# A change to a kernel

A Trainium2 kernel in raw Bass. Each change is traced through the code before it is run; then its result is given, and at the end why.

## The inputs

From the reference program:

~~~python
D_MODEL = 1024
BATCH = 1
SEQ = 1024
DEPTH = 1
CHUNK = 64
Q_BLOCK = 128
HEAD_DIM = 64
N_HEADS_FOX = 8
N_HEADS_DSA = 8
IDX_HEADS = 8
IDX_DIM = 64
TOPK_MAX = 256
ROPE_THETA = 10000.0
N_GROUPS = 4
EXPERTS_PER_GROUP = 8
N_EXPERTS = N_GROUPS * EXPERTS_PER_GROUP
TOP_K_INNER = 2
D_EXPERT = 512
EPS = 1e-6
W_FOX = N_HEADS_FOX * HEAD_DIM
W_DSA = N_HEADS_DSA * HEAD_DIM
IN_SPLITS = (W_FOX, W_FOX, W_FOX, N_HEADS_FOX,
             W_DSA, HEAD_DIM, HEAD_DIM,
             IDX_HEADS * IDX_DIM, IDX_DIM, IDX_HEADS,
             D_MODEL, D_MODEL)
IN_COLS = 3 * W_FOX + N_HEADS_FOX + W_DSA + 2 * HEAD_DIM + IDX_HEADS * IDX_DIM + IDX_DIM + IDX_HEADS + 2 * D_MODEL
POOL_WINDOWS = (2, 4, 8, 16)
POOL_GROUPS = len(POOL_WINDOWS)
POOL_WIDTH = D_MODEL // 2
POOL_GROUP_DIM = POOL_WIDTH // POOL_GROUPS
RNN_WIDTH = D_MODEL
RNN_HEADS = 16
RNN_HEAD_DIM = RNN_WIDTH // RNN_HEADS
RNN_CONV = 4
LRU_C = 8.0
D_FF = 3 * D_MODEL
FFN_CONV = 3
PLE_DIM = 256
N_BRANCH = 2
def setup_inputs(seed=0):
    out = dict(first_inputs(seed))
    for name, value in second_inputs(seed + 1).items():
        if name != "x":
            out[name + "_2"] = value
    return out
def setup_inputs(seed=0):
    import zlib
    import numpy as np
    out = dict(_drawn_inputs(seed))
    spreads = {}
    factors = {'norm1_g': 4.293,
     'b_gate': 8.0,
     'qn_fox': 8.0,
     'kn_fox': 8.0,
     'qn_dsa': 8.0,
     'kn_dsa': 8.0,
     'router_b_grp': 33.189,
     'router_b_exp': 30.842,
     'b_rg_gates_2': 21.748,
     'ffn_conv_b_2': 5.176,
     'g_ple_gate_2': 8.0,
     'g_ple_post_2': 3.818,
     'norm2_g': 3.838,
     'g_mix_pre_2': 2.877,
     'g_mix_post_2': 3.319,
     'pool_scale_2': 3.786,
     'g_ffn_post_2': 3.512}
    for name, (base, spread) in spreads.items():
        noise = np.random.default_rng([zlib.crc32(name.encode()), seed]).standard_normal(out[name].shape)
        drawn = base * np.exp(spread * noise) if base else spread * noise
        out[name] = __import__('jax').numpy.asarray(drawn.astype(out[name].dtype))
    for name, factor in factors.items():
        out[name] = (out[name] * factor).astype(out[name].dtype)
    return out
~~~

## The kernel

This version passes the check below. Parts that the changes do not touch are left out, as marked.

~~~python
from contextlib import ExitStack
import numpy as np
import concourse.bass as bass
from concourse import mybir
F32 = mybir.dt.float32
F32R = mybir.dt.float32r
BF16 = mybir.dt.bfloat16
I32 = mybir.dt.int32
ACT = mybir.ActivationFunctionType
ALU = mybir.AluOpType
AX = mybir.AxisListType
ds = bass.ds
P = 128
D = 1024
T = 1024
KD = D // P
NB = T // P
HALF = 512
HD = 64
NH = 8
TOPK = 256
EPS = 1e-6
# ... lines 23 to 74 left out
N0 = {}
_at = 0
for _name, _n in ITEMS:
    N0[_name] = _at
# ... lines 79 to 83 left out
def program(nc, A, out):
    alloc = nc.alloc_sbuf_tensor_at
    sems, suffix = {}, ""
    def S(name):
        if name not in sems:
            sems[name] = nc.alloc_semaphore(name=name + suffix)
        return sems[name]
# ... lines 91 to 103 left out
    whi = alloc("whi", [P, 2, KD, P], F32R, offset=o_whi)
    wlo = alloc("wlo", [P, 2, KD, P], F32R, offset=o_wlo)
    Ah = alloc("Ah", [P, KD, T], F32R, offset=o_ah)
    Al = alloc("Al", [P, KD, T], F32R, offset=o_al)
    Bh = alloc("Bh", [P, KD, T], F32R, offset=o_bh)
    Bl = alloc("Bl", [P, KD, T], F32R, offset=o_bl)
    C = alloc("C", [P, KD, T], F32, offset=o_c)
    TT = alloc("TT", [P, 4, T], F32, offset=o_t)
# ... lines 112 to 117 left out
    meanD = small("meanD", [P, P])
# ... lines 119 to 126 left out
    eps = small("eps", [P, 1])
# ... lines 128 to 132 left out
    def vec(name, j=0, n=1):
        return VEC[:, VCOL[name] + j:VCOL[name] + j + n]
# ... lines 135 to 217 left out
    RG = alloc("RG", [P, KD, T], F32, offset=o_bh)
# ... lines 219 to 232 left out
    acc = [nc.alloc_psum_tensor(f"acc{i}", [P, T], F32) for i in range(2)]
    XX = nc.alloc_psum_tensor("XX", [P, T], F32)
    X = [XX[:, i * HALF:(i + 1) * HALF] for i in range(2)]
    Y = nc.alloc_psum_tensor("Y", [P, T], F32)
    dram = lambda name, shape, dt=F32: nc.dram_tensor(name, shape, dt).ap()
# ... lines 238 to 245 left out
    x3T = dram("x3T", [D, T])
    tiles = lambda t: t.rearrange("(m p) n -> p m n", p=P)
    w_land = [S("w_land0"), S("w_land1")]
    w_lo, w_used = S("w_lo"), S("w_used")
    acc_free = [S("acc_free0"), S("acc_free1")]
# ... lines 251 to 271 left out
    block = stage.enter_context(nc.Block())
    chains = {}
    def chain(e, name):
        if name not in chains:
            chains[name] = Chain(e, S(f"{name}_step"))
        chains[name].e = e
        return chains[name]
    taken = [0, 0]
    def take(r):
        taken[r] += 1
        return taken[r] - 1 or None
    def product_run(pe, n0, n, ih, il, k=KD, k0=0):
        with pe.Fori(0, n // 2) as i:
            for r in range(2):
                product(pe, n0 + 2 * i + r, r, ih, il, k, k0, free=i + taken[r])
        taken[0] += n // 2
        taken[1] += n // 2
    def load(sp, n, r, src, k=KD, m=P, first=False, part=0):
        if not first:
            sp.wait_ge(w_lo, n - 1)
        sp.dma_start(wraw[:, r, 0:k, part:part + m], src).then_inc(w_land[r], 16)
    def load_run(sp, n0, n, src_of, k=KD):
# ... lines 294 to 296 left out
    def split(pool, n, r, land, k=KD, m=P, first=False):
        ch = chain(pool, "pool")
        pool.wait_ge(w_land[r], land)
        if not first:
            pool.wait_ge(w_used, n - 1)
        ch(pool.tensor_tensor(whi[:, r, 0:k, 0:m], wraw[:, r, 0:k, 0:m], one[:, 0:1].unsqueeze(2).broadcast_to([P, k, m]),
                              ALU.mult))
        pool.tensor_tensor(wlo[:, r, 0:k, 0:m], wraw[:, r, 0:k, 0:m], whi[:, r, 0:k, 0:m].bitcast(F32),
                           ALU.subtract).then_inc(w_lo, 1)
    def split_run(pool, n0, n, k=KD):
        ch = chain(pool, "pool")
# ... lines 308 to 312 left out
    def product(pe, n, r, ih, il, k=KD, k0=0, m=P, free=None, ready=None, after=None, ahead=None):
        pe.wait_ge(w_lo, n + 1)
        if free is not None:
            pe.wait_ge(acc_free[r], free)
        for j in range(k):
            if ahead is not None:
                ahead(j)
            if ready is not None:
                pe.wait_ge(ready[0], ready[1] + j + 1)
# ... lines 322 to 329 left out
        last.then_inc(w_used, 1)
# ... lines 331 to 346 left out
    def _(pool):
        ch = chain(pool, "pool")
        for t, v in ((one, 1.0), (eps, EPS), (ident, 0.0), (identb, 0.0), (causb, 0.0), (strict, 1.0), (onesb, 1.0),
                     (meanD, 1.0 / D), (meanH, 0.0)):
            ch(pool.memset(t[:], v))
        ch(pool.memset(meanH[0:HD, 0:HD], 1.0 / HD))
        ch(pool.memset(meanH[HD:P, HD:P], 1.0 / HD))
        for t in (ident, identb):
            ch(pool.affine_select(out=t[:], in_=t[:], compare_op=ALU.not_equal, fill=1.0, base=0,
                                  pattern=[[-1, P]], channel_multiplier=1))
        ch(pool.affine_select(out=causb[:], in_=causb[:], compare_op=ALU.is_ge, fill=NEG, base=0,
                              pattern=[[-1, P]], channel_multiplier=1))
        ch(pool.affine_select(out=strict[:], in_=strict[:], compare_op=ALU.is_gt, fill=0.0, base=0,
                              pattern=[[1, P]], channel_multiplier=-1))
        pool.sem_inc(S("setup"), 1)
    @block.sync
    def _(sp):
# ... lines 364 to 381 left out
        for n in range(2):
            load(sp, n, n, W1[:, :, C_IQ + n * P:C_IQ + (n + 1) * P], first=True)
        sp.wait_ge(S("xT_done"), 8)
        sp.dma_start(tiles(x0T), C[:]).then_inc(S("x0T_st"), 16)
    @block.tensor
    def _(pe):
        pe.wait_ge(S("setup"), 1)
        pe.wait_ge(S("vec_in"), 16 * N_VEC)
        for t, n in enumerate(VROWS):
            last = pe.transpose(X[0][:, t * P:t * P + n], vrows[0:n, t, :], ident[0:n, 0:n])
        last.then_inc(S("setup"), 1)
        pe.wait_ge(S("x_in"), 16 * NB)
        for m in range(KD):
            free = take(m % 2)
            if free is not None:
                pe.wait_ge(acc_free[m % 2], free)
            for b in range(NB):
                last = pe.transpose(acc[m % 2][:, b * P:(b + 1) * P], xrows[:, b, m * P:(m + 1) * P], ident[:])
            last.then_inc(S("xT_ps"), 1)
    @block.scalar
    def _(act):
        ch = chain(act, "act")
        act.wait_ge(S("setup"), 3)
        ch(act.activation(cact[:, 0, :], vec("c", 0, 8), ACT.Sigmoid))
        act.sem_inc(S("setup"), 1)
        for m in range(KD):
            act.wait_ge(S("xT_ps"), m + 1)
            ch(act.activation(C[:, m, :], acc[m % 2][:], ACT.Copy))
            act.sem_inc(acc_free[m % 2], 1)
            act.sem_inc(S("xT_done"), 1)
    @block.vector
    def _(dve):
        ch = chain(dve, "dve")
        dve.wait_ge(S("setup"), 2)
        for t, n in enumerate(VROWS):
            ch(dve.tensor_copy(VEC[:, t * P:t * P + n], X[0][:, t * P:t * P + n]))
        dve.sem_inc(S("setup"), 1)
        dve.wait_ge(S("setup"), 4)
        ch(dve.tensor_tensor(cact[:, 1, :], cact[:, 0, :], vec("c", 0, 8), ALU.mult))
        for q in range(2):
            for k in range(KD):
                dve.wait_ge(S(f"m_land{k}"), 16 * (q + 1))
                ada_rows(dve, ch, TT[:, 2 + q, :], adaraw[:, k, :], k)
            dve.sem_inc(S("ada_sum"), 1)
        dve.wait_ge(S("ada_cols"), 2)
        ch(dve.tensor_tensor(MOD[:, 0:16], X[1][:, 0:16], vec("ada_b", 0, 16), ALU.add))
        ch(dve.scalar_tensor_tensor(gm[:, 0, :], MOD[:, 8:16], 1.0, vec("norm1_g", 0, 8), ALU.add, ALU.mult))
    LN_EXP = "natural_log_exp_and_others"
    def mean_square(tag, src, tmp, wait, summed=0, on_pe=False):
        @block.scalar
        def _(act):
            ch = chain(act, "act")
            act.preload_act_table_set(LN_EXP)
            for m in range(KD):
                wait(act, m)
                if m >= 2:
                    act.wait_ge(S(tag + "_sum"), m - 1)
                ch(act.activation(tmp[:, m % 2, :], src[:, m, :], ACT.Square))
                act.sem_inc(S(tag + "_sq"), 1)
            root(act, tag, tmp[:, 2, :], (tag + "_sum", KD) if on_pe else (tag + "_mean", 1))
        @block.tensor
        def _(pe):
            if not on_pe:
                pe.wait_ge(S(tag + "_sum"), KD)
            for m in range(KD if on_pe else 1):
                if on_pe:
                    pe.wait_ge(S(tag + "_sq"), m + 1)
                add_mean(pe, tmp[:, m % 2 if on_pe else 2, :], m == 0, m == KD - 1 or not on_pe,
                         tag + ("_sum" if on_pe else "_mean"))
        @block.vector
        def _(dve):
            ch = chain(dve, "dve")
            for m in range(KD if on_pe else summed, KD):
                dve.wait_ge(S(tag + "_sq"), m + 1)
                if m == 0:
                    ch(dve.tensor_copy(tmp[:, 2, :], tmp[:, 0, :]))
                else:
                    ch(dve.tensor_tensor(tmp[:, 2, :], tmp[:, 2, :], tmp[:, m % 2, :], ALU.add))
                dve.sem_inc(S(tag + "_sum"), 1)
            newton_step(dve, ch, tag, tmp[:, 2, :], tmp[:, 3, :])
    def add_mean(pe, squares, first, last, done):
        for h in range(2):
            ins = pe.matmul(Y[:, h * HALF:(h + 1) * HALF], meanD[:], squares[:, h * HALF:(h + 1) * HALF],
                            start=first, stop=last)
        ins.then_inc(S(done), 1)
    def root(act, tag, r, mean_done):
        ch = chain(act, "act")
        act.wait_ge(S(mean_done[0]), mean_done[1])
        ch(act.activation(r, Y[:], ACT.Ln, bias=eps[:]))
        ch(act.activation(r, r, ACT.Exp, scale=-0.5))
        act.sem_inc(S(tag + "_root"), 1)
    def newton_step(dve, ch, tag, r, t):
        dve.wait_ge(S(tag + "_root"), 1)
# ... lines 475 to 480 stand in the diff
        if dve is not None:
            dve.wait_ge(S(tag + "_hi"), m + 1)
            dve.scalar_tensor_tensor(Al[:, m, :], C[:, m, :], gain(m), Ah[:, m, :].bitcast(F32), ALU.mult, ALU.subtract)\
               .then_inc(S(tag + "_lo"), 1)
    def normed(tag, src, rstd, gain, shift, dh, dl, wait, keep=False):
        @block.vector
        def _(dve):
            ch = chain(dve, "dve")
            def scale(m):
                ch(dve.scalar_tensor_tensor(src[:, m, :], src[:, m, :], gain(m), rstd, ALU.mult, ALU.mult))
                dve.sem_inc(S(tag + "_scaled"), 1)
            def low(m):
                dve.wait_ge(S(tag + "_hi"), m + 1)
                if shift is None or keep:
                    low_part = dve.tensor_tensor(dl[:, m, :], src[:, m, :], dh[:, m, :].bitcast(F32), ALU.subtract)
                else:
                    low_part = dve.scalar_tensor_tensor(dl[:, m, :], src[:, m, :], shift(m), dh[:, m, :].bitcast(F32),
                                                        ALU.add, ALU.subtract)
                low_part.then_inc(S(tag + "_lo"), 1)
            wait(dve)
            scale(0)
            scale(1)
            for m in range(KD):
                if m + 2 < KD:
                    scale(m + 2)
                low(m)
        @block.scalar
        def _(act):
            for m in range(KD):
                act.wait_ge(S(tag + "_scaled"), m + 1)
                if keep:
                    chain(act, "act")(act.activation(src[:, m, :], src[:, m, :], ACT.Identity, bias=shift(m)))
                if shift is None or keep:
                    high_part = act.activation(dh[:, m, :], src[:, m, :], ACT.Copy)
                else:
                    high_part = act.activation(dh[:, m, :], src[:, m, :], ACT.Identity, bias=shift(m))
                high_part.then_inc(S(tag + "_hi"), 1)
    N1T = alloc("N1T", [P, 4, T], F32, offset=o_bh)
    mean_square("n1", C, N1T, lambda act, m: act.wait_ge(S("xT_done"), m + 1) if m else act.wait_ge(S("xT_ps"), 8),
                on_pe=True)
    @block.tensor
    def _(pe):
        for q in range(2):
            ada_columns(pe, TT[:, 2 + q, :], X[1][:, (1 - q) * 8:(1 - q) * 8 + 8], q + 1)
    def n1_wait(dve):
        dve.wait_ge(S("x0T_st"), 16)
    normed("n1", C, N1T[:, 2, :], lambda m: gm[:, 0, m:m + 1], lambda m: MOD[:, m:m + 1], Ah, Al, n1_wait)
# ... lines 528 to 531 left out
    def swap_halves(act, dst, src, done):
        for q in range(4):
            act.dma_start(dst[32 * q:32 * q + 32, :], src[32 * (q ^ 1):32 * (q ^ 1) + 32, :]).then_inc(done, 16)
# ... lines 535 to 539 left out
    half = lambda h: slice(HD * (h % 2), HD * (h % 2) + HD)
    G0, V0, Q0 = N0["gates"], N0["fv"], N0["qkd"]
    Q_TILES = (8, 9, 10, 11, 0, 4, 1, 5, 2, 6, 3, 7)
    two_banks = (Y, XX)
    index_units = [(j, b, e) for j in range(4) for b in range(2, NB) for e in range(2)]
    dot_pairs = [(j, b, c, min(HALF, SCW[b] - c)) for j in range(4) for b in range(2, NB) for c in range(0, SCW[b], HALF)]
# ... lines 546 to 550 left out
    DOTS_FROM = 4
    def dots_after(tile):
        first = max(0, 2 * (KD * tile - DOTS_FROM))
        return first, min(len(dot_pairs), 2 * (KD * (tile + 1) - DOTS_FROM))
    @block.sync
    def _(sp):
# ... lines 557 to 559 left out
        load(sp, 4, 0, W1[:, :, C_DK:C_DK + HD], m=HD, part=HD, first=True)
        load(sp, 5, 1, W1[:, :, C_DV:C_DV + HD], m=HD)
        load(sp, 5, 1, W1[:, :, C_IW:C_IW + 8], m=8, part=HD, first=True)
        load(sp, 5, 1, W1[:, :, C_FL:C_FL + 8], m=8, part=HD + 8, first=True)
# ... lines 564 to 583 left out
    def _(pool):
        for n in range(Q0 + 12):
            split(pool, n, n % 2, landed[n], m=HD + 16 if n == 5 else P, first=n < 2)
    @block.tensor
    def _(pe):
# ... lines 589 to 592 left out
        def mean_of(src, bank, done):
# ... lines 594 to 596 left out
            last.then_inc(S(done), 1)
# ... lines 598 to 656 left out
    def _(act):
        ch = chain(act, "act")
        def out_of(n, *parts):
            act.wait_ge(w_used, n + 1)
            for dst, src, func, kw in parts:
                ch(act.activation(dst, src, func, **kw))
            act.sem_inc(acc_free[n % 2], 1)
# ... lines 664 to 687 left out
        rows = Y[:].rearrange("p (b n) -> p b n", b=NB)
# ... lines 689 to 713 left out
        def gate(j):
            act.wait_ge(w_used, G0 + j + 1)
# ... lines 716 to 718 left out
            act.sem_inc(acc_free[j % 2], 1)
            act.sem_inc(S("gate_done"), 1)
        def count_above(i):
            act.wait_ge(S("mid"), i + 1)
            for b in BY_ACT:
                ch(act.activation(junk_act[:, 0:SCW[b]], SCb[b], ACT.Sign, bias=bs[:, 2, b - 2:b - 1],
                                  scale=-1.0, accum_out=bs[:, 3, b - 2:b - 1]))
# ... lines 726 to 781 left out
        ch = chain(dve, "dve")
# ... lines 783 to 804 left out
        z, e, l, t, fz, before = (FZ[:, k, :, :] for k in (0, 1, 2, 3, 4, 5))
# ... lines 806 to 906 left out
    def _(sp):
        sp.wait_ge(S("nF_st"), 16)
        sp.wait_ge(w_used, N0["qkd"] + 12)
# ... lines 910 to 924 left out
    def _(pe):
        def scores(u):
            kind, j, b = units[u]
            for e in range(2):
                pe.wait_ge(acc_free[e], take(e))
# ... lines 930 to 983 left out
    def _(dve):
        ch = chain(dve, "dve")
        def biased(s):
# ... lines 987 to 993 left out
            bias = nFb[(2 * j + s % 2) % 4][:, 0:w] if kind == "fox" else SCb[b]
            ch(dve.tensor_tensor_reduce(Pb[s % 6][:, 0:w], acc[s % 2][:, 0:w], bias, -SCALE, 3e38, ALU.add, ALU.min,
                                        nmax(s)))
            dve.sem_inc(acc_free[s % 2], 1)
# ... lines 998 to 1028 left out
    def _(act):
        ch = chain(act, "act")
# ... lines 1031 to 1035 left out
        def turned(s):
            if s >= 4:
                act.wait_ge(S("pv"), s // 2 - 1)
            for i, (c, n) in enumerate(groups[s]):
                g = g0[s] + i
                act.wait_ge(S("p_turned"), g + 1)
                act.activation(PT[s % 4][:, c:c + n, :], X[g % 2][:, 0:n * P].rearrange("p (a b) -> p a b", b=P),
                               ACT.Copy).then_inc(S("pt_ready"), 1)
        def out_of_bank(u):
# ... lines 1045 to 1048 left out
            act.activation(dst[:, j, cols], Y[:, cols], ACT.Copy).then_inc(S("o_out"), 1)
# ... lines 1050 to 1062 left out
        for j in range(8):
            src = OF if j < 4 else OD
            act.activation(Ah[:, j, :], src[:, j % 4, :], ACT.Copy).then_inc(S("o_hi"), 1)
    @block.vector
    def _(dve):
        ch = chain(dve, "dve")
        for j in range(8):
            dve.wait_ge(S("o_hi"), 8 if j == 4 else j + 1)
            src = OF if j < 4 else OD
            ch(dve.tensor_tensor(Al[:, j, :], src[:, j % 4, :], Ah[:, j, :].bitcast(F32), ALU.subtract))
            dve.sem_inc(S("o_lo"), 1)
    @block.sync
    def _(sp):
# ... lines 1076 to 1092 left out
        sp.dma_start(C[:], tiles(x0T)).then_inc(S("x0T_in"), 16)
        def x1_out(m):
# ... lines 1095 to 1097 left out
            sp.dma_start(x1T[m * P:(m + 1) * P, :], C[:, m, :]).then_inc(S("x1T_st"), 16)
# ... lines 1099 to 1108 left out
        for m in range(KD - 3, KD):
            x1_out(m)
            if m == KD - 2:
                sp.wait_ge(w_used, N0["wout"] + 8)
# ... lines 1113 to 1116 left out
    def _(pool):
        split_run(pool, N0["proj"], 16, k=4)
        split_run(pool, N0["wout"], 8)
# ... lines 1120 to 1158 left out
    def _(dve):
        ch = chain(dve, "dve")
        with dve.Fori(0, 4) as i:
            ch.enter(i, 8)
            for r in range(2):
                m = 2 * i + r
                dve.wait_ge(S(f"gate_in{r}"), i * 32 + 32)
                for g in range(2):
                    dve.wait_ge(w_used, 2 * m + N0["proj"] + g + 1)
                    ch(dve.tensor_tensor(TT[:, 2 * r + g, :], TT[:, 2 * r + g, :], acc[g][:], ALU.mult))
                    dve.sem_inc(acc_free[g], 1)
# ... lines 1170 to 1184 left out
        for m in range(KD):
            dve.wait_ge(w_used, N0["wout"] + m + 1)
            ch(dve.scalar_tensor_tensor(C[:, m, :], acc[m % 2][:], MOD[:, 16 + m:17 + m], C[:, m, :],
                                        ALU.mult, ALU.add))
            dve.sem_inc(acc_free[m % 2], 1)
# ... lines 1190 to 1201 left out
    def _(act):
        ch = chain(act, "act")
        with act.Fori(0, 4) as i:
            for r in range(2):
                m = 2 * i + r
                act.wait_ge(S("merge_sum"), m + 1)
                act.activation(row(Bh, m), TT[:, 2 * r, :], ACT.Copy).then_inc(S("merge_hi"), 1)
        def gained(m):
            act.wait_ge(S("n2_lo"), m + 1)
            act.wait_ge(S("x1T_st"), 16 * (m + 1))
            act.activation(C[:, m, :], C[:, m, :], ACT.Copy, scale=gain2(m)).then_inc(S("n2_gained"), 1)
        act.preload_act_table_set(LN_EXP)
        for m in range(KD):
            if m:
                gained(m - 1)
            if m == KD - 1:
                act.wait_ge(S("shift_row_ps"), 1)
                act.wait_ge(w_used, N0["wout"] + 8)
                act.activation(SHROW[:], XX[:], ACT.Copy).then_inc(S("shift_row"), 1)
# ... lines 1221 to 1224 left out
            act.activation(TT[:, m % 2, :], C[:, m, :], ACT.Square).then_inc(S("n2_sq"), 1)
# ... lines 1226 to 1228 left out
    def _(pe):
        def turn_block(b):
            pe.wait_ge(acc_free[b % 2], take(b % 2))
# ... lines 1232 to 1264 left out
    def _(act):
        ch = chain(act, "act")
        act.wait_ge(S("logits"), 1)
        ch(act.activation(rLT[:], Y[0:LOGITS, :], ACT.Copy))
        act.sem_inc(S("logits"), 1)
        act.wait_ge(S("n2_mean"), 1)
        ch(act.activation(root2, X[1][:, 0:NB], ACT.Ln, bias=eps[:]))
        ch(act.activation(root2, root2, ACT.Exp, scale=-0.5))
        act.sem_inc(S("n2_root"), 1)
        act.wait_ge(S("gaps"), 1)
        ch(act.activation(rGg[:], rGg[:], ACT.Exp))
        ch(act.activation(rS[:, 3, :], rS[:, 2, :], ACT.Exp))
        act.sem_inc(S("gap_exp"), 1)
        for b in range(NB):
            act.wait_ge(S("h2_row"), b + 1)
            act.dma_start(h2rows[b * P:(b + 1) * P, :], hrow[:, b, :]).then_inc(S("h2_st"), 16)
    @block.vector
    def _(dve):
        ch = chain(dve, "dve")
# ... lines 1284 to 1294 left out
        def scaled_row(b):
            dve.wait_ge(S("h2_turned"), b + 1)
            ch(dve.scalar_tensor_tensor(hrow[:, b, :], acc[b % 2][:], root2[:, b:b + 1], SHROW[:], ALU.mult, ALU.add))
            dve.sem_inc(acc_free[b % 2], 1)
# ... lines 1299 to 1306 left out
        top, first, gap, p2, norm, gw = (rS[:, k, :] for k in range(6))
# ... lines 1308 to 1330 left out
        number, taken_by, after, before = (rNt[:, k, :] for k in range(4))
# ... lines 1332 to 1394 left out
    def _(sp):
# ... lines 1396 to 1427 left out
        sp.dma_start(RG[:], tiles(x1T)).then_inc(S("x1T_in"), 16)
# ... lines 1429 to 1511 left out
    def _(act):
# ... lines 1513 to 1517 left out
        def rows_hi(s):
            act.wait_ge(S("x_turned"), s + 1)
            turned_rows(lambda k, src: act.activation(XTh[:, k, :], src, ACT.Copy).then_inc(S("x_hi"), 1))
        def high_up(s, q, first=False):
# ... lines 1522 to 1524 left out
            act.activation(mhi[:, q, :], mraw[:, q, :], ACT.Copy).then_inc(S("up_hi"), 1)
        def high_down(s, j):
            act.wait_ge(S(f"m_land{UPS + j}"), s * 16 + 16)
            act.wait_ge(S("down_used"), s * 4 + j + 1)
            act.activation(mhi[:, UPS + j, :], mraw[:, UPS + j, :], ACT.Copy).then_inc(S("down_hi"), 1)
        def result(s):
            act.wait_ge(S("down_used"), s * 4 + 8)
            act.wait_ge(S("ys_free"), s + 1)
            act.activation(YO[:], acc[1][:], ACT.Copy).then_inc(S("y_out"), 1)
        def slot(s, first=False, last=False):
# ... lines 1535 to 1538 left out
            act.activation(SG[:], acc[0][:, 0:FE], ACT.Silu).then_inc(S("silu"), 1)
# ... lines 1540 to 1545 left out
            act.activation(HTh[:], Y[:, 0:HALF].rearrange("p (m n) -> p m n", m=4), ACT.Copy).then_inc(S("h_hi"), 1)
# ... lines 1547 to 1553 left out
        slot(0, first=True)
        with act.Fori(1, end) as s:
            slot(s)
        slot(end, last=True)
# ... lines 1558 to 1561 left out
    def _(dve):
# ... lines 1563 to 1587 left out
        def slot(s, first=False, last=False):
# ... lines 1589 to 1592 left out
            dve.tensor_tensor(Hm[:], SG[:], acc[0][:, FE:], ALU.mult).then_inc(S("hidden"), 1)
# ... lines 1594 to 1602 left out
            dve.tensor_tensor(HTl[:], Y[:, 0:HALF].rearrange("p (m n) -> p m n", m=4), HTh[:].bitcast(F32),
                              ALU.subtract).then_inc(S("h_lo"), 1)
        end = last_slot(dve)
        slot(0, first=True)
        with dve.Fori(1, end) as s:
            slot(s)
        slot(end, last=True)
        place(end)
    def sum_rows(dve, b):
        ch = chain(dve, "dve")
# ... lines 1613 to 1618 left out
    def _(sp):
        sp.wait_ge(S("experts_done"), 1)
        for b in range(NB):
            sp.dma_start(G12[:, :, b, :], ys.rearrange("(k b p) n -> b p k n", k=2, p=P)[b]).then_inc(S(f"y_in{b}"), 16)
    @block.vector
    def _(dve):
        for b in range(3):
            sum_rows(dve, b)
    stage.close()
    lasting = [n for n in sems if n.startswith(("w_", "acc_free", "y_in")) or n in ("x1T_in", "y_sum", "act_step", "dve_step", "pool_step")]
# ... lines 1629 to 1632 left out
    block = stage.enter_context(nc.Block())
    turn_banks = (acc[1], XX)
    gain3 = lambda m: vec("g_mix_pre_2", m)
    def raw_out(act, g):
        act.wait_ge(w_used, N0["pool"] + g + 1)
        chain(act, "act")(act.activation(UP[:, g, :], acc[g % 2][:], ACT.Copy))
        act.sem_inc(acc_free[g % 2], 1)
        act.sem_inc(S("u_out"), 1)
    @block.sync
    def _(sp):
# ... lines 1643 to 1645 left out
        for m in range(KD):
            sp.wait_ge(S("x2_done"), m + 1)
            sp.dma_start(x2T[m * P:(m + 1) * P, :], C[:, m, :]).then_inc(S("x2T_st"), 16)
# ... lines 1649 to 1663 left out
    def _(pool):
        ch = chain(pool, "pool")
        for j in range(4):
            split(pool, N0["pool"] + j, j % 2, landed[N0["pool"] + j])
            if j == 1:
                pool.wait_ge(S("y_turned"), KD)
                ch(pool.memset(bdr[:], 0.0))
                pool.sem_inc(S("bd_zero"), 1)
        for name, n in (("rx", 8), ("g2", 16), ("rg", 4)):
            split_run(pool, N0[name], n)
        for g in range(4):
            for r in range(2):
                n = N0["pw_rg"] + 2 * g + r
                split(pool, n, r, landed[n], (1, KD)[r])
# ... lines 1678 to 1696 left out
    def _(act):
        ch = chain(act, "act")
        act.preload_act_table_set(LN_EXP)
        for m in range(KD):
            act.wait_ge(S("x2_done"), m + 1)
            split_rows("n3", m, act=act, gain=gain3)
        for m in range(KD):
            if m >= 2:
                act.wait_ge(S("n3_sum"), m - 1)
            act.activation(TT[:, m % 2, :], C[:, m, :], ACT.Square).then_inc(S("n3_sq"), 1)
        for g in range(2):
            raw_out(act, g)
        root(act, "n3", R3, ("n3_mean", 1))
        for g in range(2, 4):
            raw_out(act, g)
    @block.vector
    def _(dve):
        ch = chain(dve, "dve")
# ... lines 1715 to 1760 left out
    def _(act):
        ch = chain(act, "act")
# ... lines 1763 to 1795 left out
            act.sem_inc(S("mult"), 1)
# ... lines 1797 to 1804 left out
        for j in range(KD):
# ... lines 1806 to 1809 left out
            act.activation(Bh[:, j, :], C[:, j, :], ACT.Copy).then_inc(S("lru_hi"), 1)
            if j < 4:
                act.wait_ge(S("pooled"), j + 1)
                act.activation(Bl2[:, j, :], UP[:, j, :], ACT.Copy).then_inc(S("d_hi"), 1)
    @block.vector
    def _(dve):
        ch = chain(dve, "dve")
# ... lines 1817 to 1832 left out
        for j in range(8):
            r = j % 2
            dve.wait_ge(w_used, N0["rx"] + j + 1)
            x, u = C[:, j, :], TT[:, 2 + r, :]
            ch(dve.tensor_tensor(u, acc[r][:], R3, ALU.mult))
            dve.sem_inc(acc_free[r], 1)
# ... lines 1839 to 1854 left out
        def low(j):
# ... lines 1856 to 1860 left out
            ch(dve.tensor_tensor(Bh[:, 1, :], row(C, j), Bh[:, 0, :].bitcast(F32), ALU.subtract))
            dve.sem_inc(S("xc_lo"), 1)
        def gate_raw(j, r):
            dve.wait_ge(w_used, 2 * j + N0["g2"] + r + 1)
            dve.wait_ge(S(f"gates2_st{r}"), j * 16 + 16)
            ch(dve.tensor_tensor(TT[:, 2 + r, :], acc[r][:], R3, ALU.mult))
            dve.sem_inc(acc_free[r], 1)
            dve.sem_inc(S("gate_raw"), 1)
        def tile(j, last):
            gate_raw(j, 0)
            dve.wait_ge(S("ri"), j + 2)
            x = row(C, j)
# ... lines 1873 to 1878 left out
            ch(dve.tensor_tensor(IN_, IN_, LG, ALU.subtract))
# ... lines 1880 to 1896 left out
        for j in range(KD):
            g = j - 4
            if g >= 0:
                dve.wait_ge(w_used, N0["pw_rg"] + 2 * g + 1)
                ch(dve.tensor_scalar(TT[:, 2, :], acc[0][:], vec("pool_scale_2", g), None, ALU.mult))
                dve.sem_inc(acc_free[0], 1)
                ch(dve.tensor_copy(Bl[:, g, :], TT[:, 2, :]))
                ch(dve.tensor_tensor(Bl2[:, g, :], TT[:, 2, :], Bl[:, g, :].bitcast(F32), ALU.subtract))
# ... lines 1905 to 1907 left out
            dve.wait_ge(w_used, n + 1)
            ch(dve.tensor_tensor(u, acc[r][:], R3, ALU.mult))
            dve.sem_inc(acc_free[r], 1)
            dve.sem_inc(S("rg_raw"), 1)
            dve.wait_ge(S("rg_out"), j + 1)
            ch(dve.tensor_tensor(C[:, j, :], C[:, j, :], u, ALU.mult))
            dve.sem_inc(S("lru_out"), 1)
            dve.wait_ge(S("lru_hi"), j + 1)
            ch(dve.tensor_tensor(Cl[:, j, :], C[:, j, :], Bh[:, j, :].bitcast(F32), ALU.subtract))
            dve.sem_inc(S("lru_lo"), 1)
            if j < 4:
                pooled(j, POOL_WINDOWS[j])
                dve.wait_ge(S("d_hi"), j + 1)
                ch(dve.tensor_tensor(Bl[:, j, :], UP[:, j, :], Bl2[:, j, :].bitcast(F32), ALU.subtract))
                dve.sem_inc(S("d_lo"), 1)
    @block.sync
    def _(sp):
# ... lines 1925 to 1929 left out
                sp.dma_start(TT[:, 2 * r + g, :], gates2[ds(m * P + g * D, P), :]).then_inc(S(f"gate_in{r}"), 16)
        for m in range(2):
            weights(m)
        sp.wait_ge(S("lru_lo"), KD)
        for r in range(2):
            sp.wait_ge(S(f"gates2_st{r}"), 16 * 9)
        for m in range(2):
            gate_pair(m, m)
        with sp.Fori(1, 4) as i:
            for r in range(2):
                weights(2 * i + r)
                sp.wait_ge(S("merged"), 2 * i + r - 1)
                gate_pair(2 * i + r, r)
        load_run(sp, N0["wo"], 8, lambda m: WO[:, :, ds(m * P, P)])
        sp.wait_ge(w_used, N0["mix"] + 16)
        sp.wait_ge(S("x2T_st"), 16 * KD)
        sp.dma_start(RG[:], tiles(x2T)).then_inc(S("x2T_in"), 16)
    @block.gpsimd
    def _(pool):
        ch = chain(pool, "pool")
        with pool.Fori(0, 8) as i:
            ch.enter(i, 2)
            for r in range(2):
# ... lines 1953 to 1958 stand in the diff
        product(pe, N0["mix"], 0, Bl, Bl2, 4, free=take(0))
        product(pe, N0["mix"] + 1, 1, Bh, Cl, free=take(1), ready=(S("lru_lo"), 0))
        with pe.Fori(0, 7) as m:
            product(pe, 2 * m + N0["mix"] + 2, 0, Bl, Bl2, 4, free=m + taken[0])
            product(pe, 2 * m + N0["mix"] + 3, 1, Bh, Cl, free=m + taken[1])
        taken[0] += 7
# ... lines 1965 to 1971 stand in the diff
        with dve.Fori(0, 4) as i:
            ch.enter(i, 8)
            for r in range(2):
                m = 2 * i + r
                dve.wait_ge(S(f"gate_in{r}"), i * 32 + 32)
                for g in range(2):
                    dve.wait_ge(w_used, 2 * m + N0["mix"] + g + 1)
                    ch(dve.tensor_tensor(TT[:, 2 * r + g, :], TT[:, 2 * r + g, :], acc[g][:], ALU.mult))
                    dve.sem_inc(acc_free[g], 1)
                ch(dve.tensor_tensor(TT[:, 2 * r, :], TT[:, 2 * r, :], TT[:, 2 * r + 1, :], ALU.add))
                dve.sem_inc(S("merge_sum"), 1)
                dve.wait_ge(S("merge_hi"), m + 1)
                ch(dve.tensor_tensor(row(Al, m), TT[:, 2 * r, :], row(Ah, m).bitcast(F32), ALU.subtract))
                dve.sem_inc(S("merged"), 1)
            ch.leave(4)
    @block.scalar
    def _(act):
        ch = chain(act, "act")
        with act.Fori(0, 4) as i:
            for r in range(2):
# ... lines 1992 to 2044 stand in the diff
        n0 = N0[f"ffn{c}"]
        @block.sync
        def _(sp):
            with sp.Fori(0 if c else 1, 8) as j:
                for r in range(2):
                    load(sp, n0 + 2 * j + r, r, WUP[:, :, ds(j * P + (c * D + r * D_FF), P)])
            if c < CH - 1:
                load_run(sp, n0 + 16, 8, lambda m: WDN[:, c * KD:(c + 1) * KD, ds(m * P, P)])
            else:
                for m in range(KD):
                    load(sp, n0 + 16 + m, m % 2, WDN[:, c * KD:(c + 1) * KD, m * P:(m + 1) * P])
                    if m == 1:
                        sp.wait_ge(w_used, n0 + 16)
                        sp.dma_start(PR[:], A["p_2"][0, 0].rearrange("(b p) n -> p b n", p=P)).then_inc(S("p_in"), 16)
                    for b in ((), (), (), (0, 1), (2, 3), (4, 5), (6,), (7,))[m]:
                        sp.dma_start(X3[:, b, :], x3T[b * P:(b + 1) * P, :]).then_inc(S("x3T_in"), 16)
                load_run(sp, N0["plep"], 8, lambda m: WPP[:, :, ds(m * P, P)], k=2)
                load_run(sp, N0["pleg"], 8, lambda m: WPG[:, :, ds(m * P, P)])
        @block.gpsimd
        def _(pool):
            split_run(pool, n0, 24)
# ... lines 2066 to 2072 stand in the diff
            product(pe, n0 + 16, 0, Bh, Bl, free=take(0), ready=(S("hid_lo"), 8 * c))
            if c == CH - 1:
                pe.wait_ge(S("p_in"), 16)
                for k in range(2):
                    for b in range(NB):
                        last = pe.transpose(p_banks[k][:, b * P:(b + 1) * P], PR[:, b, k * P:(k + 1) * P], ident[:])
                    last.then_inc(S("p_turned"), 1)
            product(pe, n0 + 17, 1, Bh, Bl, free=take(1))
            product_run(pe, n0 + 18, 6, Bh, Bl)
        @block.vector
        def _(dve):
            ch = chain(dve, "dve")
            if c == 0:
                newton_step(dve, ch, "n5", R5, TT[:, 2, :])
            with dve.Fori(0, 4) as i:
                ch.enter(i, 14)
                for r in range(2):
                    j = 2 * i + r
                    g, u = TT[:, 2 * r, :], TT[:, 1, :]
                    dve.wait_ge(w_used, 2 * j + n0 + 1)
                    ch(dve.tensor_tensor(u, acc[0][:], R5, ALU.mult))
                    dve.sem_inc(acc_free[0], 1)
                    ch(dve.tensor_scalar(g, u, vecd("ffn_conv_w_2", j + 8 * c + 48), vecd("ffn_conv_b_2", j + 8 * c),
# ... lines 2096 to 2101 left out
                    dve.wait_ge(w_used, 2 * j + n0 + 2)
                    ch(dve.tensor_tensor(u, acc[1][:], R5, ALU.mult))
                    dve.sem_inc(acc_free[1], 1)
# ... lines 2105 to 2108 left out
                    ch(dve.tensor_tensor(row(Bl, j), g, row(Bh, j).bitcast(F32), ALU.subtract))
                    dve.sem_inc(S("hid_lo"), 1)
                ch.leave(4)
            if c == 0:
                dve.wait_ge(S("x3T_st"), 16 * KD)
            if c < CH - 1:
                with dve.Fori(0, 4) as i:
                    ch.enter(i, 2)
                    for r in range(2):
                        m = 2 * i + r
                        dve.wait_ge(w_used, m + n0 + 17)
                        if c == 0:
                            ch(dve.tensor_copy(row(C, m), acc[r][:]))
                        else:
                            ch(dve.tensor_tensor(row(C, m), acc[r][:], row(C, m), ALU.add))
                        dve.sem_inc(acc_free[r], 1)
                    ch.leave(4)
            else:
                for m in range(KD):
                    dve.wait_ge(w_used, m + n0 + 17)
                    ch(dve.tensor_tensor(C[:, m, :], acc[m % 2][:], C[:, m, :], ALU.add))
                    dve.sem_inc(acc_free[m % 2], 1)
                    dve.sem_inc(S("down"), 1)
                    if m == 0:
                        for k in range(2):
                            dve.wait_ge(S("p_hi"), k + 1)
                            ch(dve.tensor_tensor(pTl[:, k, :], p_banks[k][:], pTh[:, k, :].bitcast(F32), ALU.subtract))
# ... lines 2136 to 2144 left out
        def _(act):
            ch = chain(act, "act")
            with act.Fori(0, 4) as i:
                ch.enter(i, 2)
                for r in range(2):
                    j = 2 * i + r
                    act.wait_ge(S("conv"), j + 8 * c + 1)
                    ch(act.activation(TT[:, 2 * r, :], TT[:, 2 * r, :], ACT.Gelu_apprx_tanh))
                    act.sem_inc(S("gelu"), 1)
                    act.wait_ge(S("hid"), j + 8 * c + 1)
                    act.activation(row(Bh, j), TT[:, 2 * r, :], ACT.Copy).then_inc(S("hid_hi"), 1)
                ch.leave(4)
    gain7 = lambda m: vec("g_ple_gate_2", m)
# ... lines 2158 to 2162 left out
    def _(pool):
        split_run(pool, N0["plep"], 8, k=2)
        split_run(pool, N0["pleg"], 8)
    @block.tensor
    def _(pe):
        def square_mean(j):
            pe.wait_ge(S("n7_sq"), j + 1)
            add_mean(pe, TT[:, j % 2, :], j == 0, j == KD - 1, "n7_sum")
        def turn(m):
            pe.wait_ge(S("result"), m + 1)
# ... lines 2173 to 2194 left out
    def _(act):
        ch = chain(act, "act")
        for k in range(2):
            act.wait_ge(S("p_turned"), k + 1)
            act.activation(pTh[:, k, :], p_banks[k][:], ACT.Copy).then_inc(S("p_hi"), 1)
        act.preload_act_table_set(LN_EXP)
        for m in range(KD):
# ... lines 2202 to 2204 left out
            act.activation(TT[:, m % 2, :], C[:, m, :], ACT.Square).then_inc(S("n6_sq"), 1)
        def plep_out(m):
            act.wait_ge(w_used, N0["plep"] + m + 1)
            ch(act.activation(PL[:, m, :], acc[m % 2][:], ACT.Copy))
            act.sem_inc(acc_free[m % 2], 1)
# ... lines 2210 to 2214 left out
        for m in range(KD):
# ... lines 2216 to 2221 left out
            act.activation(TT[:, m % 2, :], C[:, m, :], ACT.Square).then_inc(S("n7_sq"), 1)
# ... lines 2223 to 2241 left out
    def _(dve):
        ch = chain(dve, "dve")
# ... lines 2244 to 2259 left out
        def gate_raw(m):
            dve.wait_ge(w_used, N0["pleg"] + m + 1)
            ch(dve.tensor_tensor(TT[:, m % 2, :], acc[m % 2][:], R7, ALU.mult))
            dve.sem_inc(acc_free[m % 2], 1)
# ... lines 2264 to 2274 left out
        for m in range(KD):
# ... lines 2276 to 2279 left out
            dve.sem_inc(S("result"), 1)
# ... lines 2281 to 2283 left out
    def _(sp):
        for m in range(KD):
            sp.wait_ge(S("out_row"), m + 1)
            sp.dma_start(OUT[:, :, m * P:(m + 1) * P], rows_out(m).rearrange("p (b n) -> p b n", b=NB))\
              .then_inc(S(f"out_st{m % 4}"), 16)
        for r in range(4):
            sp.wait_ge(S(f"out_st{r}"), 32)
# ... lines 2291 to 2301 left out
def routing_constants():
    rows = np.arange(2 * T, dtype=np.int32).reshape(NB, P, 2).transpose(1, 2, 0).copy()
# ... lines 2304 to 2322 left out
~~~

## The check

Each version is built for the chip and then run in the instruction-level simulator with its race detector on. The run must end, and the outputs must be finite and agree with the reference within bounds. A version can fail by a data race, a semaphore race, a deadlock, NaN or inf, wrong values, a read of memory that it has not written, or a refusal by the build. The simulator fills memory that was never written with NaN and refuses most reads of bytes that still belong to an earlier tile.

## Change 1, to the kernel above

~~~diff
--- before.py
+++ after.py
@@ -475,6 +475,41 @@
         ch(dve.scalar_tensor_tensor(t, r, -0.5, r, ALU.mult, ALU.mult))
         ch(dve.scalar_tensor_tensor(t, Y[:], EPS, t, ALU.add, ALU.mult))
         ch(dve.scalar_tensor_tensor(r, t, 1.5, r, ALU.add, ALU.mult))
+    def half(h):
+        return slice(h * HALF, (h + 1) * HALF)
+    def product_half(pe, r, h, ih, il, done, ready=None, after=None):
+        for j in range(KD):
+            if ready is not None:
+                pe.wait_ge(ready[0], ready[1] + j + 1)
+            o = acc[r][:, half(h)]
+            pe.matmul(o, whi[:, r, j, :], ih[:, j, half(h)], start=(j == 0), stop=False)
+            pe.matmul(o, whi[:, r, j, :], il[:, j, half(h)], start=False, stop=False)
+            last = pe.matmul(o, wlo[:, r, j, :], ih[:, j, half(h)], start=False, stop=(j == KD - 1))
+            if after is not None and j < KD - 1:
+                after(j)
+        last.then_inc(done, 1)
+        if after is not None:
+            after(KD - 1)
+    def mean_half(pe, h, squares, first, last, done):
+        pe.matmul(Y[:, half(h)], meanD[:], squares[:, half(h)], start=first, stop=last).then_inc(done, 1)
+    def root_half(act, tag, r, h, mean):
+        ch = chain(act, "act")
+        act.wait_ge(S(tag + "_mean"), mean)
+        ch(act.activation(r[:, half(h)], Y[:, half(h)], ACT.Ln, bias=eps[:]))
+        ch(act.activation(r[:, half(h)], r[:, half(h)], ACT.Exp, scale=-0.5))
+        act.sem_inc(S(tag + "_root"), 1)
+    def newton_half(dve, ch, tag, r, t, h):
+        r, t, y = r[:, half(h)], t[:, half(h)], Y[:, half(h)]
+        dve.wait_ge(S(tag + "_root"), h + 1)
+        ch(dve.scalar_tensor_tensor(t, r, -0.5, r, ALU.mult, ALU.mult))
+        ch(dve.scalar_tensor_tensor(t, y, EPS, t, ALU.add, ALU.mult))
+        ch(dve.scalar_tensor_tensor(r, t, 1.5, r, ALU.add, ALU.mult))
+    def high_half(act, tag, m, h, gain):
+        act.activation(Ah[:, m, half(h)], C[:, m, half(h)], ACT.Copy, scale=gain(m)).then_inc(S(tag + "_hi"), 1)
+    def low_half(dve, tag, m, h, gain):
+        dve.wait_ge(S(tag + "_hi"), KD * h + m + 1)
+        dve.scalar_tensor_tensor(Al[:, m, half(h)], C[:, m, half(h)], gain(m), Ah[:, m, half(h)].bitcast(F32),
+                                 ALU.mult, ALU.subtract).then_inc(S(tag + "_lo"), 1)
     def split_rows(tag, m, act=None, dve=None, gain=None):
         if act is not None:
             act.activation(Ah[:, m, :], C[:, m, :], ACT.Copy, scale=gain(m)).then_inc(S(tag + "_hi"), 1)
@@ -1953,6 +1988,11 @@
                 split(pool, N0["mix"] + 2 * i + r, r, i * 16 + landed[N0["mix"] + r], (4, 8)[r])
             ch.leave(8)
         split_run(pool, N0["wo"], 8)
+    def squares_mean(pe, h):
+        pe.wait_ge(S("n4_sum"), 7 + h)
+        mean_half(pe, h, TT[:, 2, :], True, False, S("n4_mean"))
+        pe.wait_ge(S("n4_sq7"), h + 1)
+        mean_half(pe, h, TT[:, 1, :], False, True, S("n4_mean"))
     @block.tensor
     def _(pe):
         pe.wait_ge(S("py_lo"), 4)
@@ -1965,7 +2005,17 @@
         taken[1] += 7
         product(pe, N0["wo"], 0, Ah, Al, free=take(0), ready=(S("merged"), 0))
         product(pe, N0["wo"] + 1, 1, Ah, Al, free=take(1))
-        product_run(pe, N0["wo"] + 2, 6, Ah, Al)
+        product_run(pe, N0["wo"] + 2, 4, Ah, Al)
+        def mean4(j):
+            if j == 1:
+                squares_mean(pe, 0)
+        for r in range(2):
+            pe.wait_ge(w_lo, N0["wo"] + 7 + r)
+            pe.wait_ge(acc_free[r], take(r))
+            product_half(pe, r, 0, Ah, Al, S("wo_half"))
+        product_half(pe, 0, 1, Ah, Al, w_used, after=mean4)
+        product_half(pe, 1, 1, Ah, Al, w_used)
+        squares_mean(pe, 1)
     @block.vector
     def _(dve):
         ch = chain(dve, "dve")
@@ -1992,53 +2042,104 @@
                 m = 2 * i + r
                 act.wait_ge(S("merge_sum"), m + 1)
                 act.activation(row(Ah, m), TT[:, 2 * r, :], ACT.Copy).then_inc(S("merge_hi"), 1)
-    def after_product(tag, n0, gain, residual_in, stored, result, *split):
-        def copied(act, m):
-            act.wait_ge(w_used, n0 + m + 1)
-            ch = chain(act, "act")
+    gain5 = lambda m: vec("g_ffn_pre_2", m)
+    R4, R5 = TT[:, 2, :], TT[:, 3, :]
+    @block.scalar
+    def _(act):
+        ch = chain(act, "act")
+        act.preload_act_table_set(LN_EXP)
+        for m in range(6):
+            act.wait_ge(w_used, N0["wo"] + m + 1)
             ch(act.activation(C[:, m, :], acc[m % 2][:], ACT.Copy))
             act.sem_inc(acc_free[m % 2], 1)
-        mean_square(tag, C, TT, copied)
-        finish(tag, gain, residual_in, stored, result, *split)
-    def finish(tag, gain, residual_in, stored, result, next_weights, split_as=None, split_gain=None):
-        @block.vector
-        def _(dve):
-            ch = chain(dve, "dve")
-            dve.wait_ge(S(residual_in), 16)
+            if m >= 2:
+                act.wait_ge(S("n4_sum"), m - 1)
+            act.activation(TT[:, m % 2, :], C[:, m, :], ACT.Square).then_inc(S("n4_sq"), 1)
+        def last_pair(h):
+            if h == 0:
+                act.wait_ge(S("wo_half"), 1)
+                act.wait_ge(S("n4_sum"), 5)
+            else:
+                act.wait_ge(w_used, N0["wo"] + 7)
+            act.activation(TT[:, 0, half(h)], acc[0][:, half(h)], ACT.Square).then_inc(S("n4_sq"), 1)
+            ch(act.activation(C[:, 6, half(h)], acc[0][:, half(h)], ACT.Copy))
+            if h == 0:
+                act.wait_ge(S("wo_half"), 2)
+                act.wait_ge(S("n4_sum"), 6)
+            else:
+                act.sem_inc(acc_free[0], 1)
+                act.wait_ge(w_used, N0["wo"] + 8)
+            act.activation(TT[:, 1, half(h)], acc[1][:, half(h)], ACT.Square).then_inc(S("n4_sq7"), 1)
+            ch(act.activation(C[:, 7, half(h)], acc[1][:, half(h)], ACT.Copy))
+            act.sem_inc(S("wo_out"), 1)
+            if h == 1:
+                act.sem_inc(acc_free[1], 1)
+        def rows5(h):
+            for m in range(KD):
+                act.wait_ge(S("n4_added"), KD * h + m + 1)
+                high_half(act, "n5", m, h, gain5)
+                if m >= 2:
+                    act.wait_ge(S("n5_sum"), KD * h + m - 1)
+                act.activation(TT[:, m % 2, half(h)], C[:, m, half(h)], ACT.Square).then_inc(S("n5_sq"), 1)
+        last_pair(0)
+        root_half(act, "n4", R4, 0, 2)
+        last_pair(1)
+        root_half(act, "n4", R4, 1, 4)
+        rows5(0)
+        rows5(1)
+        root(act, "n5", R5, ("n5_sum", 2 * KD))
+    @block.vector
+    def _(dve):
+        ch = chain(dve, "dve")
+        for m in range(6):
+            dve.wait_ge(S("n4_sq"), m + 1)
+            if m == 0:
+                ch(dve.tensor_copy(TT[:, 2, :], TT[:, 0, :]))
+            else:
+                ch(dve.tensor_tensor(TT[:, 2, :], TT[:, 2, :], TT[:, m % 2, :], ALU.add))
+            dve.sem_inc(S("n4_sum"), 1)
+        def seventh(h):
+            dve.wait_ge(S("n4_sq"), 7 + h)
+            ch(dve.tensor_tensor(TT[:, 2, half(h)], TT[:, 2, half(h)], TT[:, 0, half(h)], ALU.add))
+            dve.sem_inc(S("n4_sum"), 1)
+        def rows(h):
+            newton_half(dve, ch, "n4", R4, TT[:, 3, :], h)
+            dve.wait_ge(S("wo_out"), h + 1)
             for m in range(KD + 1):
                 if m < KD:
-                    ch(dve.scalar_tensor_tensor(C[:, m, :], C[:, m, :], vec(gain, m), TT[:, 2, :], ALU.mult, ALU.mult))
-                    ch(dve.tensor_tensor(C[:, m, :], C[:, m, :], RG[:, m, :], ALU.add))
-                    dve.sem_inc(S(tag + "_added"), 1)
-                if m and split_as:
-                    split_rows(split_as, m - 1, dve=dve, gain=split_gain)
-        @block.sync
-        def _(sp):
-            next_weights(sp)
-            for m in range(KD):
-                sp.wait_ge(S(tag + "_added"), m + 1)
-                sp.dma_start(result[m * P:(m + 1) * P, :], C[:, m, :]).then_inc(S(stored), 16)
-    def first_up(sp):
+                    c = C[:, m, half(h)]
+                    ch(dve.scalar_tensor_tensor(c, c, vec("g_mix_post_2", m), R4[:, half(h)], ALU.mult, ALU.mult))
+                    ch(dve.tensor_tensor(c, c, RG[:, m, half(h)], ALU.add))
+                    dve.sem_inc(S("n4_added"), 1)
+                    if h == 0 and m == 1:
+                        seventh(1)
+                if m:
+                    low_half(dve, "n5", m - 1, h, gain5)
+        seventh(0)
+        dve.wait_ge(S("x2T_in"), 16)
+        rows(0)
+        rows(1)
+    @block.sync
+    def _(sp):
         for r in range(2):
             load(sp, N0["ffn0"] + r, r, WUP[:, :, r * D_FF:r * D_FF + P])
-    after_product("n4", N0["wo"], "g_mix_post_2", "x2T_in", "x3T_st", x3T, first_up, "n5", lambda m: vec("g_ffn_pre_2", m))
-    gain5 = lambda m: vec("g_ffn_pre_2", m)
-    R5 = TT[:, 3, :]
-    @block.scalar
-    def _(act):
         for m in range(KD):
-            act.wait_ge(S("n4_added"), m + 1)
-            split_rows("n5", m, act=act, gain=gain5)
-            if m >= 2:
-                act.wait_ge(S("n5_sum"), m - 1)
-            act.activation(TT[:, m % 2, :], C[:, m, :], ACT.Square).then_inc(S("n5_sq"), 1)
-        root(act, "n5", R5, ("n5_sum", KD))
+            sp.wait_ge(S("n4_added"), KD + m + 1)
+            sp.dma_start(x3T[m * P:(m + 1) * P, :], C[:, m, :]).then_inc(S("x3T_st"), 16)
     @block.tensor
     def _(pe):
-        def after(j):
-            pe.wait_ge(S("n5_sq"), j + 1)
-            add_mean(pe, TT[:, j % 2, :], j == 0, j == KD - 1, "n5_sum")
-        product(pe, N0["ffn0"], 0, Ah, Al, free=take(0), ready=(S("n5_lo"), 0), after=after)
+        def square_mean(h):
+            def after(j):
+                pe.wait_ge(S("n5_sq"), KD * h + j + 1)
+                mean_half(pe, h, TT[:, j % 2, :], j == 0, j == KD - 1, S("n5_sum"))
+            return after
+        for h in range(2):
+            for r in range(2):
+                if h == 0:
+                    pe.wait_ge(w_lo, N0["ffn0"] + r + 1)
+                    pe.wait_ge(acc_free[r], take(r))
+                product_half(pe, r, h, Ah, Al, w_used if h else S("up_half"),
+                             (S("n5_lo"), KD * h) if r == 0 else None, None if r else square_mean(h))
     CH = D_FF // D
     p_banks = (XX, Y)
     for c in range(CH):
@@ -2066,7 +2167,6 @@
         @block.tensor
         def _(pe):
             if c == 0:
-                product(pe, n0 + 1, 1, Ah, Al, free=take(1))
                 product_run(pe, n0 + 2, 14, Ah, Al)
             else:
                 product_run(pe, n0, 16, Ah, Al)
~~~

### Trace

1. The diff, in order.
 - Hunk 1 adds `half`, `product_half`, `mean_half`, `root_half`, `newton_half`, `high_half`, `low_half` in `program`: acc, Y, Ah, Al, C.
 - Hunk 2 adds `squares_mean`: TT rows 1 and 2 into Y, waits on n4_sum and n4_sq7.
 - Hunk 3 cuts the wo run from 6 to 4 tiles and runs tiles 6 and 7 as halves: wo_half, w_used, acc_free.
 - Hunk 4 replaces `after_product`/`finish` with ACT, DVE, SP and PE blocks for n4 and n5, by halves. It adds up_half.
 - Hunk 5 drops the ffn0 second product, now done in the half form.

2. Tile and slot counts. `product_run(pe, N0["wo"] + 2, 4, ...)` covers tiles 2 to 5. The new loop waits `w_lo` for N0["wo"]+7 and +8, which are tiles 6 and 7. Each takes one `take(r)`, the same total of three more per slot after the first pair. `w_used` rises to wo+7 and wo+8 only from the h=1 passes. In ffn0, tiles 0 and 1 give two more increments, so `product_run(pe, n0 + 2, 14, ...)` starts at the right count.

3. Semaphore values for n4. DVE reaches n4_sum 6 after rows 0 to 5, `seventh(0)` makes 7, and `seventh(1)` makes 8. `squares_mean(pe, 0)` waits for 7 and n4_sq7 1; `squares_mean(pe, 1)` waits for 8 and 2. n4_mean goes to 2, then 4, matching `root_half(..., 0, 2)` and `(..., 1, 4)`.

4. Could this be a deadlock? ACT does `last_pair(0)`, then waits for n4_mean 2. PE gives that within `product_half(pe, 0, 1, ..., after=mean4)` at j=1, needing n4_sum 7 and n4_sq7 1, both from half 0. ACT then needs `w_used` wo+7, given after that product. DVE's `rows(0)` needs n4_root 1 and wo_out 1, then `seventh(1)` needs n4_sq 8, from `last_pair(1)` after wo+7. `squares_mean(pe, 1)` follows both products. No cycle appears.

5. What does the name `half` mean when these helpers run? Hunk 1 writes `def half(h): return slice(h * HALF, (h + 1) * HALF)` at the indentation of `program`. Further down, the unchanged line `half = lambda h: slice(HD * (h % 2), HD * (h % 2) + HD)` stands at the same indentation, in the same function. The helper bodies are closures, and Python resolves a closed-over name when it is called. They are first called in the wo and n4 blocks, far below that line. No printed line binds the name again.

6. The real slices are therefore `half(0)` = 0:64 and `half(1)` = 64:128, not 0:512 and 512:1024. `product_half` for wo tile 6 writes only acc[0] columns 0 to 127; 128 to 1023 keep tile 4. ACT copies only 128 columns into C rows 6 and 7. `rows(0)` and `rows(1)` scale and add the residual in only 128 columns, while SP stores all of `C[:, m, :]` to x3T. Ah and Al in columns 128 upward still hold the merged operand. These errors alone make the results wrong on every schedule.

7. Does the narrow slice also change the PSUM banks? A bank has 512 fp32 columns. With 512-wide halves, acc[0] h=0 lies in its first bank and h=1 in its second. With slices 0:64 and 64:128 both lie in the first bank, and on the same partitions. The intended separation of a reader and a writer rests on those two banks.

8. The order on acc[0]. PE runs `product_half(pe, 0, 0)` and raises wo_half to 1, runs `product_half(pe, 1, 0)` and raises it to 2, then immediately starts `product_half(pe, 0, 1, ...)`, writing acc[0] columns 64:128. No acc_free wait precedes that second pass; the only waits for it come after j=1 inside `mean4`. ACT in `last_pair(0)` waits for wo_half 1 and n4_sum 5, then reads `acc[0][:, 0:64]` with Square and Copy. Nothing makes PE wait for those reads before j=0 and j=1 of the second pass. From j=2 on, PE has waited for n4_sq7 1, which follows them.

9. Can they really meet? PE's `acc_free[1]` for tile 7 is released by ACT's copy of row 5, after which ACT still has a full 1024-column Square of row 5 and the n4_sum 5 wait. By the Trainium skill (ScalarE: Activation LUTs) that Square costs roughly 1 µs. In that time PE runs the 24 short matmuls of tile 7 half 0 and reaches acc[0] again. The overlap is plausible, and no semaphore orders it in any case. The Trainium skill's PSUM page says that a TensorE write and a ScalarE read in one bank and quadrant collide even at disjoint columns.

10. The same for acc[1]. `last_pair(0)` reads `acc[1][:, 0:64]` after wo_half 2. PE's `product_half(pe, 1, 1)` comes after `mean4`, which waits for n4_sq7 1, raised by the Square. The Copy of `acc[1][:, half(0)]` follows that Square, and PE has no wait on it. PE still has j=2 to 7 of acc[0] to run, so a meeting is less likely, yet nothing orders it either.

11. Y at h=1. `squares_mean(pe, 1)` waits for n4_sum 8, raised by `seventh(1)` after `newton_half` of half 0 on the DVE chain, and that followed the ACT Ln. The shared bank of Y is thus safe there.

12. Could NaN come first? `root(act, "n5", R5, ("n5_sum", 2 * KD))` reads all of Y, while only columns 0:128 were renewed. The rest is stale data, whose last writer stands in omitted lines, so a negative under Ln is possible but undecided. It would come later than step 8.

13. Weighing. The rebinding of `half` is certain. Its first effect that a race detector can report is PE writing acc[0]'s first bank with no order against ACT's read in `last_pair(0)`. Wrong values are certain too, but they are judged only at the end of a run, and NaN rests on unseen lines. The forecast is a race through a PSUM bank conflict, with finite wrong values as the nearest alternative if the conflict is not reported.

Verdict before the run: it fails with a data race (chance of passing: 3 in 100).

### Result

The version failed with a data race.

~~~text
PsumBankConflict: PSUM bank conflict (core 0): PE WRITE(acc0) and the earlier Activation READ(acc0) both use PSUM bank 0, partitions 0-31, and nothing orders them: the earlier instruction is Activation instruction #1405 and engine PE is only synchronized with Activation instructions through #1402.
Prior Instruction I-15509 : ACT Activation out=[dt.float32@C_56_set+6144:[[8192, 128], [1, 64]]] in=[dt.float32@acc0_set:[[1024, 128], [1, 64]], 0, 1, 0] func=ActivationFunctionType.Copy  update:S[act_step]++1
Current Instruction I-15285 :  PE Matmult out=[dt.float32@acc0_set+64:[[1024, 128], [1, 64]]] in=[dt.float32r@Ah_52_set+64:[[8192, 128], [1, 64]], dt.float32r@whi_50_set:[[2048, 128], [1, 128]]] start_tensor_calc=True stop_tensor_calc=False tile_size=(128, 128) tile_position=(0, 0) 
~~~

## Trying a fix

Steps 5 to 8 found this fault. PE's write at acc0+64 opens the second pass of `product_half`; Activation #1405 is the 64-column Copy of `acc[0]` into C, and PE is synchronized only through #1402. The helpers need 512-column slices under a name nothing rebinds, while older callers keep `half`.

~~~diff
--- before.py
+++ after.py
@@ -476,5 +476,5 @@
         ch(dve.scalar_tensor_tensor(t, Y[:], EPS, t, ALU.add, ALU.mult))
         ch(dve.scalar_tensor_tensor(r, t, 1.5, r, ALU.add, ALU.mult))
-    def half(h):
+    def t_half(h):
         return slice(h * HALF, (h + 1) * HALF)
     def product_half(pe, r, h, ih, il, done, ready=None, after=None):
@@ -482,8 +482,8 @@
             if ready is not None:
                 pe.wait_ge(ready[0], ready[1] + j + 1)
-            o = acc[r][:, half(h)]
-            pe.matmul(o, whi[:, r, j, :], ih[:, j, half(h)], start=(j == 0), stop=False)
-            pe.matmul(o, whi[:, r, j, :], il[:, j, half(h)], start=False, stop=False)
-            last = pe.matmul(o, wlo[:, r, j, :], ih[:, j, half(h)], start=False, stop=(j == KD - 1))
+            o = acc[r][:, t_half(h)]
+            pe.matmul(o, whi[:, r, j, :], ih[:, j, t_half(h)], start=(j == 0), stop=False)
+            pe.matmul(o, whi[:, r, j, :], il[:, j, t_half(h)], start=False, stop=False)
+            last = pe.matmul(o, wlo[:, r, j, :], ih[:, j, t_half(h)], start=False, stop=(j == KD - 1))
             if after is not None and j < KD - 1:
                 after(j)
@@ -492,13 +492,13 @@
             after(KD - 1)
     def mean_half(pe, h, squares, first, last, done):
-        pe.matmul(Y[:, half(h)], meanD[:], squares[:, half(h)], start=first, stop=last).then_inc(done, 1)
+        pe.matmul(Y[:, t_half(h)], meanD[:], squares[:, t_half(h)], start=first, stop=last).then_inc(done, 1)
     def root_half(act, tag, r, h, mean):
         ch = chain(act, "act")
         act.wait_ge(S(tag + "_mean"), mean)
-        ch(act.activation(r[:, half(h)], Y[:, half(h)], ACT.Ln, bias=eps[:]))
-        ch(act.activation(r[:, half(h)], r[:, half(h)], ACT.Exp, scale=-0.5))
+        ch(act.activation(r[:, t_half(h)], Y[:, t_half(h)], ACT.Ln, bias=eps[:]))
+        ch(act.activation(r[:, t_half(h)], r[:, t_half(h)], ACT.Exp, scale=-0.5))
         act.sem_inc(S(tag + "_root"), 1)
     def newton_half(dve, ch, tag, r, t, h):
-        r, t, y = r[:, half(h)], t[:, half(h)], Y[:, half(h)]
+        r, t, y = r[:, t_half(h)], t[:, t_half(h)], Y[:, t_half(h)]
         dve.wait_ge(S(tag + "_root"), h + 1)
         ch(dve.scalar_tensor_tensor(t, r, -0.5, r, ALU.mult, ALU.mult))
@@ -506,8 +506,8 @@
         ch(dve.scalar_tensor_tensor(r, t, 1.5, r, ALU.add, ALU.mult))
     def high_half(act, tag, m, h, gain):
-        act.activation(Ah[:, m, half(h)], C[:, m, half(h)], ACT.Copy, scale=gain(m)).then_inc(S(tag + "_hi"), 1)
+        act.activation(Ah[:, m, t_half(h)], C[:, m, t_half(h)], ACT.Copy, scale=gain(m)).then_inc(S(tag + "_hi"), 1)
     def low_half(dve, tag, m, h, gain):
         dve.wait_ge(S(tag + "_hi"), KD * h + m + 1)
-        dve.scalar_tensor_tensor(Al[:, m, half(h)], C[:, m, half(h)], gain(m), Ah[:, m, half(h)].bitcast(F32),
+        dve.scalar_tensor_tensor(Al[:, m, t_half(h)], C[:, m, t_half(h)], gain(m), Ah[:, m, t_half(h)].bitcast(F32),
                                  ALU.mult, ALU.subtract).then_inc(S(tag + "_lo"), 1)
     def split_rows(tag, m, act=None, dve=None, gain=None):
@@ -2062,6 +2062,6 @@
             else:
                 act.wait_ge(w_used, N0["wo"] + 7)
-            act.activation(TT[:, 0, half(h)], acc[0][:, half(h)], ACT.Square).then_inc(S("n4_sq"), 1)
-            ch(act.activation(C[:, 6, half(h)], acc[0][:, half(h)], ACT.Copy))
+            act.activation(TT[:, 0, t_half(h)], acc[0][:, t_half(h)], ACT.Square).then_inc(S("n4_sq"), 1)
+            ch(act.activation(C[:, 6, t_half(h)], acc[0][:, t_half(h)], ACT.Copy))
             if h == 0:
                 act.wait_ge(S("wo_half"), 2)
@@ -2070,6 +2070,6 @@
                 act.sem_inc(acc_free[0], 1)
                 act.wait_ge(w_used, N0["wo"] + 8)
-            act.activation(TT[:, 1, half(h)], acc[1][:, half(h)], ACT.Square).then_inc(S("n4_sq7"), 1)
-            ch(act.activation(C[:, 7, half(h)], acc[1][:, half(h)], ACT.Copy))
+            act.activation(TT[:, 1, t_half(h)], acc[1][:, t_half(h)], ACT.Square).then_inc(S("n4_sq7"), 1)
+            ch(act.activation(C[:, 7, t_half(h)], acc[1][:, t_half(h)], ACT.Copy))
             act.sem_inc(S("wo_out"), 1)
             if h == 1:
@@ -2081,5 +2081,5 @@
                 if m >= 2:
                     act.wait_ge(S("n5_sum"), KD * h + m - 1)
-                act.activation(TT[:, m % 2, half(h)], C[:, m, half(h)], ACT.Square).then_inc(S("n5_sq"), 1)
+                act.activation(TT[:, m % 2, t_half(h)], C[:, m, t_half(h)], ACT.Square).then_inc(S("n5_sq"), 1)
         last_pair(0)
         root_half(act, "n4", R4, 0, 2)
@@ -2101,5 +2101,5 @@
         def seventh(h):
             dve.wait_ge(S("n4_sq"), 7 + h)
-            ch(dve.tensor_tensor(TT[:, 2, half(h)], TT[:, 2, half(h)], TT[:, 0, half(h)], ALU.add))
+            ch(dve.tensor_tensor(TT[:, 2, t_half(h)], TT[:, 2, t_half(h)], TT[:, 0, t_half(h)], ALU.add))
             dve.sem_inc(S("n4_sum"), 1)
         def rows(h):
@@ -2108,7 +2108,7 @@
             for m in range(KD + 1):
                 if m < KD:
-                    c = C[:, m, half(h)]
-                    ch(dve.scalar_tensor_tensor(c, c, vec("g_mix_post_2", m), R4[:, half(h)], ALU.mult, ALU.mult))
-                    ch(dve.tensor_tensor(c, c, RG[:, m, half(h)], ALU.add))
+                    c = C[:, m, t_half(h)]
+                    ch(dve.scalar_tensor_tensor(c, c, vec("g_mix_post_2", m), R4[:, t_half(h)], ALU.mult, ALU.mult))
+                    ch(dve.tensor_tensor(c, c, RG[:, m, t_half(h)], ALU.add))
                     dve.sem_inc(S("n4_added"), 1)
                     if h == 0 and m == 1:
~~~

With `t_half`, the two passes over acc[0], acc[1] and Y fall into separate banks and together cover all 1024 columns, so both the conflict and the stale columns go. The risk is a second fault in the handover that narrow slices hid. The counts of n4_sum, n4_mean, n5_sq, n5_sum and acc_free, recounted, close without a cycle, and each reuse of a TT row follows its last reader. A pass is likely. Chance of passing: 88 in 100.

The patched version passed the check.

The pass confirms that the rename removes the reported conflict and yields values within bounds; the patched version was not run on a chip. It cures the fault, adds no wait and gives up no part of the change. Each renamed use was tested only together with the others. Renaming the later `half = lambda h: ...` instead would also serve, but its callers, on which the try's "older callers keep `half`" rests, stand in left-out lines.

## Why change 1 failed

Two rules decide the case. Python looks a closed-over name up at the call; the message bears this out with operands 64 columns wide and the write at `acc0_set+64`. A TensorE write and a ScalarE read in one bank and quadrant collide at disjoint columns too, which the message and the Trainium skill on PSUM state. Before the change, ACT copied `acc[m % 2]` only after `w_used` had counted the whole product, and PE refilled it only after `acc_free`. On the chip the two accesses would collide only if they overlap in time, with a `PSUM_COLLISION` error and possibly wrong data for the reader, and the columns from 128 upward would be computed wrongly in any case (not run).

The trace in hindsight. The forecast was right, and steps 5 to 8 decided it.
Step 8 holds as worded: the waits inside `mean4` come after j=1, so nothing orders j=0 and j=1 behind ACT's reads.
Step 11 holds for the write it names: `seventh(1)` follows `newton_half` of half 0, so the writes of `squares_mean(pe, 1)` are ordered behind the reads of half 0.
The result settles that the Copy of tile 6 is an unordered reader. Step 9's timing was an estimate, and step 12 rested on omitted lines. The wrong values named in step 6 do not appear in the patched version, which agrees with the reference within bounds.

To carry over. When a change adds a helper to a long function, search the whole function for any other binding of the same name, and recompute the slices at the call; where banks stand in for waits, check the real column range against 512 fp32 columns.
